# A change to a kernel

A Trainium2 kernel in Tile. Each change is traced through the code before it is run; then its result is given, and at the end why.

## The inputs

From the reference program:

~~~python
D_MODEL = 1024
BATCH = 1
SEQ = 256
DEPTH = 1
CHUNK = 64
D_MIX = 2 * D_MODEL
SSD_WIDTH = D_MIX // 2
SSD_HEAD_DIM = 64
SSD_HEADS = SSD_WIDTH // SSD_HEAD_DIM
SSD_GROUPS = 2
SSD_HPG = SSD_HEADS // SSD_GROUPS
SSD_STATE = 128
SSD_CONV = 4
SSD_CONV_CH = SSD_WIDTH + 2 * SSD_GROUPS * SSD_STATE
SC_WIDTH = D_MIX - SSD_WIDTH
SC_GROUP_DIM = 64
SC_GROUPS = SC_WIDTH // SC_GROUP_DIM
SC_CONV = 3
IN_COLS = SSD_WIDTH + SSD_CONV_CH + SSD_HEADS + 3 * SC_WIDTH
N_EXPERT_GROUPS = 4
EXPERTS_PER_GROUP = 8
N_EXPERTS = N_EXPERT_GROUPS * EXPERTS_PER_GROUP
TOP_K_IN_GROUP = 2
D_FF_EXPERT = D_MODEL // 2
EXPERT_BLOCK = 128
EPS = 1e-6
D_MIX_2 = D_MODEL
D_LRU = D_MIX_2 // 2
LRU_BLOCKS = 8
LRU_BLOCK = D_LRU // LRU_BLOCKS
CONV_WIDTH = 4
LRU_C = 8.0
GLA_HEADS = 4
GLA_DV = (D_MIX_2 - D_LRU) // GLA_HEADS
GLA_DK = GLA_DV // 2
GLA_K = GLA_HEADS * GLA_DK
GLA_V = GLA_HEADS * GLA_DV
GATE_RANK = 16
GATE_TAU = 16.0
D_FF = ((8 * D_MODEL // 3 + 255) // 256) * 256
def setup_inputs(seed=0):
    out = dict(first_inputs(seed))
    for name, value in second_inputs(seed + 1).items():
        if name != "x":
            out[name + "_2"] = value
    return out
def setup_inputs(seed=0):
    import zlib
    import numpy as np
    out = dict(_drawn_inputs(seed))
    spreads = {}
    factors = {'norm1_2': 2.931,
     'lru_ba_2': 42.729,
     'lru_bi_2': 33.63,
     'gla_b_alpha_2': 8.0,
     'gla_norm_2': 6.733,
     'norm2_2': 4.272,
     'final_norm_2': 7.755,
     'conv_b_2': 4.27}
    for name, (base, spread) in spreads.items():
        noise = np.random.default_rng([zlib.crc32(name.encode()), seed]).standard_normal(out[name].shape)
        drawn = base * np.exp(spread * noise) if base else spread * noise
        out[name] = __import__('jax').numpy.asarray(drawn.astype(out[name].dtype))
    for name, factor in factors.items():
        out[name] = (out[name] * factor).astype(out[name].dtype)
    return out
~~~

## The kernel

This version passes the check below. Parts that the changes do not touch are left out, as marked.

~~~python
from collections import deque
from contextlib import ExitStack
import concourse.bass as bass
import concourse.tile as tile
from concourse import mybir
from concourse._compat import with_exitstack
F32 = mybir.dt.float32
F32R = mybir.dt.float32r
I32 = mybir.dt.int32
BF16 = mybir.dt.bfloat16
AF = mybir.ActivationFunctionType
ALU = mybir.AluOpType
AX = mybir.AxisListType
PSUM = bass.MemoryType.PSUM
D = 1024
T = 256
NE = 32
CAP = 32
EPS = 1e-6
RING = 5
FAR = 1000
NF = 22
# ... lines 23 to 26 left out
class Rows:
# ... lines 28 to 30 left out
    def add(self, ap, count):
        self.items.append((self.n, count, ap))
# ... lines 33 to 35 left out
def kernel_body(ctx: ExitStack, tc: tile.TileContext, *aps, dbg=None, stage=9):
# ... lines 37 to 39 left out
    V, S, P, G = nc.vector, nc.scalar, nc.tensor, nc.gpsimd
# ... lines 41 to 43 left out
    const = ctx.enter_context(tc.tile_pool(name="const", bufs=1, reuse_waits="tile"))
    ring = ctx.enter_context(tc.tile_pool(name="ring", bufs=RING))
    split = ctx.enter_context(tc.tile_pool(name="split", bufs=1, reuse_waits="tile"))
    big = ctx.enter_context(tc.tile_pool(name="big", bufs=1, reuse_waits="tile"))
    ctx.enter_context(tc.manual_schedule())
    small = ctx.enter_context(tc.tile_pool(name="small", bufs=2))
    pa = ctx.enter_context(ExitStack())
    work = pa.enter_context(tc.tile_pool(name="pa", bufs=1, reuse_waits="tile"))
    x_in = A["x"].rearrange("o (a p) d -> p (o a) d", p=128)
    h = big.tile([128, 2, D], F32, name="h")
# ... lines 54 to 56 left out
    G.iota(iot, pattern=[[1, 128]], base=0, channel_multiplier=-1)
    ident = const.tile([128, 128], F32, name="ident")
    V.tensor_scalar(ident, iot, 0.0, None, op0=ALU.is_equal)
    identb = const.tile([128, 128], BF16, name="identb")
    V.tensor_scalar(identb, iot, 0.0, None, op0=ALU.is_equal)
    after = const.tile([128, 128], BF16, name="after")
    V.tensor_scalar(after, iot, 0.0, -1.0e30, op0=ALU.is_lt, op1=ALU.mult)
    strict = const.tile([128, 128], F32, name="strict")
    V.tensor_scalar(strict, iot, 0.0, None, op0=ALU.is_gt)
# ... lines 66 to 68 left out
    def gain_rows(nm, eng=None):
        t = big.tile([128, D], F32, name="gain", tag="gain", bufs=2)
        ap = A[nm]
        (eng or nc.sync).dma_start(t, bass.AP(tensor=ap.tensor, offset=ap.offset, ap=[[0, 128], [1, D]]))
# ... lines 73 to 107 left out
            return ring.tile(shape, F32, name="raw", tag="raw")
# ... lines 109 to 115 left out
    def raw_rows(ap, k0, n=4):
        t = raw_tile([128, 4, D])
# ... lines 118 to 137 left out
    G.iota(wfirst, pattern=[[-1, NE]], base=NE, channel_multiplier=0, allow_small_or_imprecise_dtypes=True)
    slots = const.tile([128, 128], F32, name="slots")
    G.iota(slots, pattern=[[1, 128]], base=-FAR, channel_multiplier=0, allow_small_or_imprecise_dtypes=True)
# ... lines 141 to 157 left out
    def rsqrt_of(v, y, tmp, steps=3):
        V.tensor_scalar(tmp.bitcast(I32), v.bitcast(I32), 1, None, op0=ALU.logical_shift_right)
        V.tensor_scalar(y.bitcast(I32), tmp.bitcast(I32), -1.0, MAGIC, op0=ALU.mult, op1=ALU.add)
        for _ in range(steps):
# ... lines 162 to 164 left out
    def token_rstd(src, scratch):
        ss = small.tile([128, 2], F32, name="ss")
        S.activation(scratch[:, 0, :], src[:, 0, :], AF.Square, accum_out=ss[:, 0:1])
        V.scalar_tensor_tensor(scratch[:, 1, :], src[:, 1, :], 1.0, src[:, 1, :], op0=ALU.mult, op1=ALU.mult,
                               accum_out=ss[:, 1:2])
        v = small.tile([128, 2], F32, name="v")
        V.tensor_scalar(v, ss, 1.0 / D, EPS, op0=ALU.mult, op1=ALU.add)
        y = small.tile([128, 2], F32, name="y")
        tmp = small.tile([128, 2], F32, name="tmp")
        rsqrt_of(v, y, tmp)
        return y
    def norm_rows(dst, src, gain):
        y = token_rstd(src, dst)
        for a in range(2):
            V.scalar_tensor_tensor(dst[:, a, :], src[:, a, :], y[:, a:a + 1], gain, op0=ALU.mult, op1=ALU.mult)
    HALF = [(a, n, slice(n * 512, (n + 1) * 512)) for a in range(2) for n in range(2)]
    def rstd_chain(v, y, t):
        V.tensor_scalar(t.bitcast(I32), v.bitcast(I32), 1, None, op0=ALU.logical_shift_right)
        V.tensor_scalar(y.bitcast(I32), t.bitcast(I32), -1.0, MAGIC, op0=ALU.mult, op1=ALU.add)
        V.tensor_scalar(v, v, -0.5, None, op0=ALU.mult)
        for _ in range(3):
            for a in range(2):
# ... lines 187 to 194 stand in the diff
                P.transpose(pt[:, kk, :], src[a][:, k * 128:(k + 1) * 128], ident)
            ks, ts = slice(4 * n, 4 * n + 4), slice(a * 128, (a + 1) * 128)
            S.activation(hi[:, ks, ts], pt, AF.Copy)
            V.tensor_tensor(lo[:, ks, ts], pt, hi[:, ks, ts].bitcast(F32), op=ALU.subtract)
    def across(y, dg):
        for a in range(2):
            V.tensor_scalar(dg[:, a, :], ident, y[:, a:a + 1], None, op0=ALU.mult)
# ... lines 202 to 207 stand in the diff
        lo = split.tile([128, 1024], F32R, name="lo", tag="lo", bufs=bufs)
        n = shape[0] * shape[1]
        hv = hi[:, :n].rearrange("p (a b) -> p a b", a=shape[0])
        lv = lo[:, :n].rearrange("p (a b) -> p a b", a=shape[0])
        S.activation(hv, src, AF.Copy)
        lo_on[0].tensor_tensor(lv, src, hv.bitcast(F32), op=ALU.subtract)
        return hv, lv
    def mm3(o, wh, wl, xh, xl, first, last):
        P.matmul(o, wh, xh, start=first, stop=False)
        P.matmul(o, wh, xl, start=False, stop=False)
        P.matmul(o, wl, xh, start=False, stop=last)
    due = {}
    cur = [0]
    def at(i, f, *args):
        due.setdefault(i, []).append((f, args))
    def later(n, f, *args):
        at(cur[0] + n, f, *args)
    pre = {}
    def at_pre(i, f, *args):
        pre.setdefault(i, []).append((f, args))
    def later_pre(n, f, *args):
        at_pre(cur[0] + n, f, *args)
    def run_units(units, ahead=2, ready=(), pool=lambda i: False):
        n = len(units)
        ready = list(ready)
        while len(ready) < min(ahead, n):
            ready.append(units[len(ready)][0]())
        prev = None
        for i in range(n):
            cur[0] = i
            lo_on[0] = G if pool(i + ahead) else V
            if len(ready) <= i + ahead < n:
                ready.append(units[i + ahead][0]())
            for f, args in pre.pop(i, []):
                f(*args)
            res = units[i][1](ready[i])
            ready[i] = None
            if prev:
                prev()
            for f, args in due.pop(i, []):
                f(*args)
            prev = (lambda f=units[i][2], r=res: f(r)) if units[i][2] else None
        lo_on[0] = V
        cur[0] = n
        if prev:
            prev()
        while due or pre:
            cur[0] = min([*due, *pre])
            for f, args in pre.pop(cur[0], []) + due.pop(cur[0], []):
                f(*args)
# ... lines 258 to 260 left out
    def softplus_parts(x, dst, u):
        S.activation(u, x, AF.Abs)
        S.activation(u, u, AF.Exp, scale=-1.0)
        for f in log1p_steps(u, dst):
            f()
    def conv_taps(dst, o, w, n):
        S.activation(dst, o, AF.Copy, scale=w(n - 1))
# ... lines 268 to 275 left out
    eloads.append((NE - 1, "d"))
    def load_expert():
        if eloads:
            e, m = eloads.popleft()
            t = EW[e, m] = raw_tile([128, 4, D] if m == "d" else [128, 8, 512])
            src = {"g": wg, "u": wu, "d": wd}[m][e].rearrange("(k p) c -> p k c", p=128)
            n = (4 if m == "d" else 8) // (4 if e == NE - 1 else 1)
            for k in range(0, t.shape[1], n):
                nc.sync.dma_start(t[:, k:k + n, :], src[:, k:k + n, :])
            if not eloads:
                more_raw(None, 0)
        elif skip:
            skip.pop()
# ... lines 289 to 292 left out
    R2 = {}
    loads2 = deque([("kq", 1024), ("lx", 0), ("v", 1536), ("lg", 512), ("g", 2048), (("wo", 0), 0), (("wo", 1), 0)])
    for c in range(11):
        loads2.append((("fi", c), 0))
        if c % 2 == 1:
            loads2.append((("fo", c // 2), 0))
    loads2.append((("fo", 5), 0))
    def load_next2():
        if loads2:
            nm, c0 = loads2.popleft()
            if nm[0] == "wo":
                R2[nm] = raw_rows(wo2, 4 * nm[1])
            elif nm[0] == "fo":
                R2[nm] = raw_rows(wfo, 4 * nm[1], min(4, NF - 4 * nm[1]))
            elif nm[0] == "fi":
                t = R2[nm] = raw_tile([128, 8, 2, 256])
                for i in range(2):
                    c0 = i * 128 * NF + nm[1] * 256
                    nc.sync.dma_start(t[:, :, i, :], wfi[:, c0:c0 + 256].rearrange("(k p) c -> p k c", p=128))
            elif nm == "kq":
                t = R2[nm] = raw_tile([128, 8, 512])
                for c in (256, 0):
                    nc.sync.dma_start(t[:, :, c:c + 256], wcols("w_in_2", c0 + c, 256))
            else:
                R2[nm] = raw_cols("w_in_2", c0)
# ... lines 318 to 321 left out
    hnh = work.tile([128, 8, T], F32R, name="hnh", tag="hnh")
    hnl = work.tile([128, 8, T], F32R, name="hnl", tag="hnl")
# ... lines 324 to 336 left out
    for _ in range(RING):
        load_next()
    with ExitStack() as pp:
        psp = pp.enter_context(tc.tile_pool(name="psA0", bufs=1, space=PSUM, reuse_waits="tile"))
        xn = work.tile([128, 2, D], F32, name="xn", tag="xdt")
        norm_rows(xn, h, gmix)
        to_channels([xn[:, a, :] for a in range(2)], lambda a, n: psp.tile([128, 4, 128], F32, name="tp", tag="tp", bufs=4), hnh, hnl)
    ps = psum_a.enter_context(tc.tile_pool(name="psA", bufs=1, space=PSUM, reuse_waits="tile"))
    sums = ps.tile([64, T], F32, name="sums")
    def col_unit(src, c0, after, m=128, tag="mm"):
# ... lines 347 to 353 stand in the diff
        return sp, mm, after
    dtx = work.tile([16, T], F32, name="dtx")
    ac = work.tile([16, T], F32, name="ac")
    ach = work.tile([64, T], F32R, name="ach")
    sel = work.tile([64, 16], F32R, name="sel")
    nega = work.tile([128, 16], F32, name="nega")
    tmaj = work.tile([128, 5, 16], F32, name="tmaj")
    ts32 = [work.tile([128, 2, 16], F32, name=f"ts{i}") for i in range(3)]
    V.memset(ach.bitcast(F32), 0.0)
    V.memset(sel.bitcast(F32), 0.0)
    for r in (0, 32):
        V.tensor_copy(sel[r:r + 16, :], ident[:16, :16])
    def turned(dst_shape, rows):
        n = rows.shape[0]
        pt = ps.tile(dst_shape, F32, name="tp", tag="tp")
# ... lines 369 to 371 left out
    def turned_back(tok, n):
        pt = ps.tile([16, T], F32, name="tp", tag="tp")
# ... lines 374 to 378 left out
    def dt_a():
        S.activation(nega, alog, AF.Exp)
        V.tensor_copy(ts32[0], turned([128, 2, 16], dtx))
        later(1, dt_b)
    def dt_b():
        softplus_parts(ts32[0], ts32[1], ts32[2])
        later(1, dt_c)
    def dt_c():
# ... lines 387 to 389 left out
        later(1, dt_d)
    def dt_d():
        pt = turned_back(ts32[2], 16)
        for b in range(2):
            s = slice(b * 128, (b + 1) * 128)
            V.tensor_tensor_scan(ac[:, s], ones[:16], pt[:, s], 0.0, op0=ALU.mult, op1=ALU.add)
        later(1, dt_e)
    def dt_e():
        S.activation(ach[0:16, :], ac, AF.Copy)
# ... lines 399 to 403 left out
    def turn_rows(rows, cols, r0, n):
        tr = ps.tile([128, 128], F32, name="tp", tag="tp")
        P.transpose(tr[:, :n], rows[r0:r0 + n, :], ident[r0:r0 + n, r0:r0 + n])
        V.tensor_copy(cols[:, r0:r0 + n], tr[:, :n])
    def after_xbc(dst, t):
        def f(o):
            acc = work.tile([128, T], F32, name="cacc", bufs=2)
            conv_taps(acc, o, lambda j: cols1[:, c_cw + 12 * j + t:c_cw + 12 * j + t + 1], 4)
            later(1, lambda: S.activation(dst, acc, AF.Silu, bias=cols1[:, c_cb + t:c_cb + t + 1]))
# ... lines 413 to 416 left out
    def do_cb(g):
        p = ps.tile([128, 384], F32, name="tp", tag="tp")
        P.matmul(p[:, 0:256], bc[:, g, 0:128], bc[:, 2 + g, :], start=True, stop=True)
        P.matmul(p[:, 256:384], bc[:, g, 128:256], bc[:, 2 + g, 128:256], start=True, stop=True)
        S.activation(cb[:, g, :], p, AF.Copy)
    xdt = {}
    def do_xdt(j):
        if j == 0:
            xdt["t"] = work.tile([128, 2, D], F32, name="xdt", tag="xdt")
        p = ps.tile([128, 2, 128], F32, name="tp", tag="tp")
# ... lines 427 to 433 left out
    def do_decay(j):
        e = work.tile([128, 2, 384], F32, name="ed", bufs=3)
        for i in range(2):
# ... lines 437 to 441 left out
            P.matmul(p[:, 0:128], identb, after, start=False, stop=False)
            P.matmul(p[:, 256:384], identb, after, start=False, stop=True)
            for b, r in enumerate((2, 4, 3)):
                s = slice(b * 128, (b + 1) * 128)
# ... lines 446 to 449 left out
    def do_y(j):
        e = E.pop(j)
        p = ps.tile([128, T], F32, name="yp", tag="yp")
        for i in range(2):
            c = slice(j * 128 + i * 64, j * 128 + (i + 1) * 64)
# ... lines 455 to 457 left out
    def do_ysq(j):
        sq = work.tile([128, T], F32, name="sq", bufs=3)
        S.activation(sq, xs[:, j, :], AF.Square)
# ... lines 461 to 465 left out
        later(1, sm)
    def after_z(j):
        def f(o):
# ... lines 469 to 471 left out
            later(1, do_ysq, j)
# ... lines 473 to 476 left out
    def rows_rstd(src, n, c, key):
        v = work.tile([16, T], F32, name="rr" + key)
        sst[key] = v
        S.activation(v[:n], src, AF.Copy, scale=1.0 / c)
        def mid():
            V.tensor_scalar(ts32[0][:, :, :n], turned([128, 2, 16], v[:n])[:, :, :n], EPS, None, op0=ALU.add)
            rsqrt_of(ts32[0][:, :, :n], ts32[1][:, :, :n], ts32[2][:, :, :n])
        def end():
            S.activation(v[:n], turned_back(ts32[1], n)[:n], AF.Copy)
        later(1, mid)
        later(2, end)
    def do_ssd_scale(g):
        p = ps.tile([128, T], F32, name="tp", tag="tp")
# ... lines 490 to 493 left out
    def make_selb():
        sst["selb"] = selb = work.tile([16, D], F32, name="selb", tag="bc")
        G.tensor_copy(selb.rearrange("p (h c) -> p h c", h=16),
# ... lines 497 to 506 left out
    def after_c(j):
        def f(o):
            if j % 4 == 0:
                scc["t"] = work.tile([128, 4, T], F32, name="scc", tag="scc")
            S.activation(scc["t"][:, j % 4, :], o, AF.Copy)
# ... lines 512 to 514 left out
    def after_v(j):
        def f(o):
            u = scc["t"][:, j % 4, :]
            V.tensor_tensor(u, u, o, op=ALU.mult)
            later(1, conv_taps, sc[:, j, :], u,
# ... lines 520 to 523 left out
    def after_b(j):
        def f(o):
            V.tensor_tensor(sc[:, j, :], sc[:, j, :], o, op=ALU.mult)
            later(1, do_scsq, j)
# ... lines 528 to 530 left out
    def do_scsq(j):
        sq = work.tile([128, T], F32, name="sq", bufs=3)
        S.activation(sq, sc[:, j, :], AF.Square)
# ... lines 534 to 537 left out
        later(1, sm)
    def src(nm):
        return lambda: R[nm]
    gains = []
    units = [col_unit(src("bc"), t * 128, after_xbc(bc[:, t, :], 8 + t)) for t in range(4)]
    units.append(col_unit(lambda: wdt, 0, after_dt, m=16))
    units += [col_unit(src(f"xs{t // 4}"), (t % 4) * 128, after_xbc(xs[:, t, :], t)) for t in range(8)]
    for hf in range(2):
        for nm, mk in (("c", after_c), ("v", after_v), ("b", after_b)):
            units += [col_unit(src(f"{nm}{hf}"), i * 128, mk(hf * 4 + i)) for i in range(4)]
    units += [col_unit(src(f"z{j // 4}"), (j % 4) * 128, after_z(j)) for j in range(8)]
# ... lines 549 to 552 left out
    at(15, lambda: G.tensor_tensor(wr, wr, cols2[:, c_nffn:c_nffn + 8].unsqueeze(2).to_broadcast([128, 8, 36]),
                                   op=ALU.mult))
    at(16, lambda: gains.append(gain_rows("norm_ffn")))
# ... lines 556 to 569 left out
    po, yhi = {}, {}
    ylo = {}
    def split_rows(m, g):
        if g == 0:
            yhi[m] = work.tile([128, 8, T], F32R, name="yhi", tag=("hnh", "xdt")[m])
            if m == 0:
                lo = work.tile([128, 8, T], F32R, name="ylo", tag="hnl")
                ylo[0, 0], ylo[0, 1] = lo[:, 0:4, :], lo[:, 4:8, :]
        if m == 1:
            ylo[1, g] = work.tile([128, 4, T], F32R, name="ylo", tag=("scc", "bc")[g])
        js = slice(4 * g, 4 * g + 4)
# ... lines 581 to 602 stand in the diff
    korder = list(range(8, 16)) + list(range(8))
    units += [row_unit(k, i) for i, k in enumerate(korder)]
    early = []
    for j in range(2):
        at(len(units) - 2 + j, lambda j=j: early.append(piece_split(0, j)))
    run_units(units)
    pa.close()
    c2 = ctx.enter_context(tc.tile_pool(name="c2", bufs=1, reuse_waits="tile"))
    wa2 = c2.tile([128, 4, 64], F32, name="wa2")
    wi2 = c2.tile([128, 4, 64], F32, name="wi2")
    wal = c2.tile([16, 256], F32, name="wal")
# ... lines 614 to 616 left out
    def block2_consts():
# ... lines 618 to 623 left out
        t1_, t2_ = [small.tile([128, 4], F32, name=f"lam{i}") for i in range(2)]
# ... lines 625 to 628 left out
        gains.append(gain_rows("final_norm", nc.gpsimd))
        V.tensor_tensor(gc, cols2[:, c_fn:c_fn + 8], cols2[:, c_n1:c_n1 + 8], op=ALU.mult)
    moe = ExitStack()
    mo = moe.enter_context(tc.tile_pool(name="mo", bufs=1, reuse_waits="tile"))
    xn = mo.tile([128, 2, D], F32, name="xnf")
    rkm = mo.tile([128, 2, NE], F32, name="rkm")
    gt = mo.tile([128, 2, NE], F32, name="gtd")
    cnti = mo.tile([1, NE], I32, name="cnti")
    cmax = mo.tile([1, 1], I32, name="cmax")
    mx_stack = ExitStack()
    mx = mx_stack.enter_context(tc.tile_pool(name="mx", bufs=1, reuse_waits="tile"))
    mr_stack = ExitStack()
    more_raw(mr_stack.enter_context(tc.tile_pool(name="mr", bufs=1, reuse_waits="tile")), 2)
    for _ in range(2):
        load_expert()
    XS = {}
    hT = mx.tile([128, 8, T], F32, name="hT", tag="xse", bufs=2)
# ... lines 646 to 655 stand in the diff
            for kk in range(4):
                P.transpose(pt[:, kk, :], h[:, a, n * 512 + kk * 128:n * 512 + (kk + 1) * 128], ident)
            d = hT[:, 4 * n:4 * n + 4, a * 128:(a + 1) * 128]
            if a:
                V.tensor_copy(d, pt)
            else:
                S.activation(d, pt, AF.Copy)
        G.tensor_tensor(xn[:, a, :], h[:, a, :], gffn, op=ALU.mult)
    for a in range(2):
        for k in range(8):
            P.matmul(L[:, a, :], hT[:, k, a * 128:(a + 1) * 128], wr[:, k, :], start=(k == 0), stop=(k == 7))
# ... lines 667 to 673 left out
    sq = big.tile([128, D], F32, name="gain", tag="gain", bufs=2)
    for a in range(2):
        S.activation(sq, h[:, a, :], AF.Square, accum_out=ss[:, a:a + 1])
    def rstd_steps():
        v = small.tile([128, 2], F32, name="v")
        y = small.tile([128, 2], F32, name="y")
        t = small.tile([128, 2], F32, name="t")
        c = [slice(a, a + 1) for a in range(2)]
        steps = [lambda: V.tensor_scalar(v, ss, 1.0 / D, EPS, op0=ALU.mult, op1=ALU.add),
# ... lines 683 to 685 left out
        for _ in range(3):
# ... lines 687 to 707 left out
    gl = L[:, :, 0:4]
# ... lines 709 to 714 left out
    chain = first_max(gl, 4, mg, og)
# ... lines 716 to 724 left out
    for i, f in enumerate(chain):
        f()
        if i >= 6 and steps:
            steps.pop(0)()
            if not steps:
                for n in range(2):
                    for a in range(2):
                        x = xn[:, a, n * 512:(n + 1) * 512]
                        S.activation(x, x, AF.Copy, scale=rs[:, a:a + 1])
    ex, d, gw = t1(4, "ex"), t1(1, "d"), t1(1, "gw")
    def gates():
# ... lines 736 to 738 left out
        for a in range(2):
            S.activation(ex[:, a, :], ex[:, a, :], AF.Exp, scale=rs[:, a:a + 1], accum_out=gw[:, a, :])
            S.activation(d[:, a, :], d[:, a, :], AF.Exp, scale=rs[:, a:a + 1])
        g1, g2 = t1(1, "g1"), t1(1, "g2")
        V.tensor_scalar(g1, d, 1.0, None, op0=ALU.add)
        V.tensor_tensor(g1, g1, gw, op=ALU.mult)
        V.reciprocal(g1, g1)
        V.tensor_tensor(g2, g1, d, op=ALU.mult)
# ... lines 747 to 751 left out
    with ExitStack() as pp:
# ... lines 753 to 765 left out
        def slots_turn(g):
# ... lines 767 to 770 left out
            S.activation(c, p, AF.Copy)
# ... lines 772 to 778 left out
        V.tensor_tensor(ex, gl, bcl(mg, 4), op=ALU.subtract)
        V.tensor_tensor(d, m2, m1, op=ALU.subtract)
        HS = {}
        def gather(g, hf):
            if g == 0:
                p = ps.tile([128, 4, 128], F32, name="gp", tag="mm", bufs=3)
            else:
                p = ps.tile([128, 4, 128], F32, name="gp", tag="gp")
            for kk in range(4):
                k = 4 * hf + kk
                for a in range(2):
                    P.matmul(p[:, kk, :], xn[:, a, k * 128:(k + 1) * 128], OT[g][:, a, :], start=(a == 0),
                             stop=(a == 1))
            ks = slice(4 * hf, 4 * hf + 4)
# ... lines 793 to 795 left out
            src = p.rearrange("p k (e c) -> p k e c", e=4)
            S.activation(xv[:, :, :, 0:32], src, AF.Copy)
            V.tensor_tensor(xv[:, :, :, 32:64], src, xv[:, :, :, 0:32].bitcast(F32), op=ALU.subtract)
        P1, PY = {}, {}
        def piece(e, j):
            x0 = 64 * (e % 4)
            def mm(w):
# ... lines 803 to 811 left out
            return (lambda: piece_split(e, j)), mm, None
        def evac(e, i):
            t = mx.tile([64, 512], F32, name=f"p1s{i}")
            S.activation(t, P1[e, i], AF.Copy)
            P1[e, i] = t
        def turn(e):
            p = ps.tile([128, 4, 64], F32, name="p2", tag="p2")
            for i in range(2):
                t = P1.pop((e, i))
# ... lines 821 to 826 left out
        def down(e, f):
            if e % 4 == 0 and f == 0:
                PY[e // 4] = [ps.tile([128, 512], F32, name=f"py{n}") for n in range(2)]
            r = slice(32 * (e % 4), 32 * (e % 4) + 32)
# ... lines 831 to 836 left out
        def y_out(g):
            yh = split.tile([128, D], F32R, name="hi", tag="hi", bufs=4)
            yl = split.tile([128, D], F32R, name="lo", tag="lo", bufs=4)
            gs = CT[g][1]
            for n in range(2):
                ns = slice(n * 512, (n + 1) * 512)
                S.activation(yh[:, ns], PY[g][n], AF.Copy, scale=gs)
                V.scalar_tensor_tensor(yl[:, ns], PY[g][n], gs, yh[:, ns].bitcast(F32), op0=ALU.mult, op1=ALU.subtract)
            ysb[g] = yh, yl
        def combine(g, a, n, tag=("pc", 2)):
            p = ps.tile([128, 512], F32, name="pc", tag=tag[0], bufs=tag[1])
            ns = slice(n * 512, (n + 1) * 512)
            for i in range(2):
                P.matmul(p, CT[g][0][:, a, :], ysb[g][i][:, ns], start=(i == 0), stop=(i == 1))
            V.tensor_tensor(h[:, a, ns], h[:, a, ns], p, op=ALU.add)
        def overflow():
            mr_stack.close()
            over = nc.values_load(cmax[0:1, 0:1], min_val=0, max_val=T)
            with tc.If(over > CAP), ExitStack() as ov:
                op_ = ov.enter_context(tc.tile_pool(name="ov", bufs=1))
                ow = ov.enter_context(tc.tile_pool(name="ow", bufs=2))
                def block(e, base):
# ... lines 859 to 902 left out
                    for n in range(2):
                        ns = slice(n * 512, (n + 1) * 512)
# ... lines 905 to 910 left out
                    for a in range(2):
                        for n in range(2):
                            ns = slice(n * 512, (n + 1) * 512)
# ... lines 914 to 922 left out
        X2, early2 = {}, []
        def pools2():
            hn = ctx.enter_context(tc.tile_pool(name="hn", bufs=1, side="right", reuse_waits="tile"))
            X2["pool"] = ExitStack()
            xc = X2["pool"].enter_context(tc.tile_pool(name="xc", bufs=1, side="right", reuse_waits="tile"))
            X2["hi"], X2["lo"] = [hn.tile([128, 8, T], F32R, name=f"hn{i}") for i in "hl"]
            X2["g"] = xc.tile([128, 2, D], F32, name="g2")
            X2["x"] = xc.tile([128, 512], F32, name="junk2")
            X2["sh"], X2["sg"] = [small.tile([128, 2, 2], F32, name=f"s{i}") for i in "hg"]
# ... lines 932 to 941 left out
        def last_turned(g):
            c = CT[g][0].rearrange("p a t -> p (a t)")
            hi, lo = X2["hi"], X2["lo"]
# ... lines 945 to 972 left out
        ps = pp.enter_context(tc.tile_pool(name="psE", bufs=1, space=PSUM, reuse_waits="tile"))
# ... lines 974 to 1007 left out
        run_units([piece(e, j) for e in range(NE) for j in range(8)], ready=early)
# ... lines 1009 to 1014 left out
    with ExitStack() as pc:
        hnh, hnl = X2["hi"], X2["lo"]
        gains += [gain_rows("norm2_2", nc.gpsimd), gain_rows("final_norm_2", nc.gpsimd)]
        mix = ExitStack()
        mw = mix.enter_context(tc.tile_pool(name="mw", bufs=1, reuse_waits="tile"))
        rsb = mw.tile([128, T], F32, name="rsb")
        v4, y4, t4 = [small.tile([128, 4], F32, name=f"w{i}") for i in range(3)]
        v1, v2, y1, y2, t2 = v4[:, 0:2], v4[:, 2:4], y4[:, 0:2], y4[:, 2:4], t4[:, 0:2]
        dg = mw.tile([128, 2, 128], F32, name="dg", tag="sq2", bufs=2)
# ... lines 1024 to 1036 left out
        ps = psm.enter_context(tc.tile_pool(name="psC", bufs=1, space=PSUM, reuse_waits="tile"))
        def buf(name, tag=None, dt=F32):
            return mw.tile([128, 4, T], dt, name=name, tag=tag or name)
        SCALE = 4
# ... lines 1041 to 1056 left out
        def more_bufs():
            nonlocal al, s2, vt
            X2["pool"].close()
            mw2 = mix.enter_context(tc.tile_pool(name="mw2", bufs=1, side="right", reuse_waits="tile"))
            al, s2, vt = [mw2.tile([128, 4, T], F32, name=n, tag=n) for n in ("al", "s2", "vt")]
            vt = vt.rearrange("p (a c) t -> p a (c t)", a=2)
# ... lines 1063 to 1083 left out
            p = ps.tile([128, 2, T], F32, name="tp", tag="tq")
# ... lines 1085 to 1098 left out
        def lru_u():
            S.activation(s2, s2, AF.Sqrt)
            G.tensor_tensor(s2, s2, ix, op=ALU.mult)
# ... lines 1102 to 1104 left out
        def after_lg(t):
            def f(o):
                nonlocal gl
                if t == 0:
                    gl = X2["mw2"].tile([128, 4, T], F32, name="gl", tag="gl")
                V.tensor_tensor(gl[:, t, :], o, rsb, op=ALU.mult)
# ... lines 1111 to 1113 left out
        def lru_gelu():
            S.activation(gl, gl, AF.Gelu_apprx_tanh)
        def lru_out(t):
            if t == 0:
                act["lh"], act["ll"] = [X2["mw2"].tile([128, 4, T], F32R, name="l" + n, tag=n) for n in ("al", "s2")]
            V.tensor_tensor(gl[:, t, :], gl[:, t, :], rg[:, t, :], op=ALU.mult)
            S.activation(act["lh"][:, t, :], gl[:, t, :], AF.Copy)
        def lru_lo(t):
            V.tensor_tensor(act["ll"][:, t, :], gl[:, t, :], act["lh"][:, t, :].bitcast(F32), op=ALU.subtract)
# ... lines 1123 to 1126 left out
        Z = {}
        def after_z(o):
            V.tensor_tensor(zs, o[:16], rsb[:16], op=ALU.mult)
            later_pre(1, zf)
        def zf():
            Z["p"] = p = ps.tile([128, 2, T], F32, name="tp", tag="tp")
            for j in range(2):
                P.matmul(p[:, j, :], wal[:, j * 128:(j + 1) * 128], zs, start=True, stop=True)
            later(0, zexp)
        def zexp():
# ... lines 1137 to 1139 left out
            S.activation(zu, zu, AF.Exp, scale=-1.0)
            poly = log1p_steps(zu, za)
            def steps(n):
                for _ in range(n):
                    poly.pop(0)()
                if poly:
                    later(1, steps, 2)
                else:
                    later(1, la)
            later(1, steps, 4)
        def la():
# ... lines 1151 to 1156 left out
            later(2, lambda: [S.activation(za, za, AF.Exp, scale=1.0 / 16),
                              S.activation(eb.unsqueeze(3), be, AF.Exp, scale=1.0 / 16)])
            later(2, kq_decay)
# ... lines 1160 to 1163 left out
        def after_k(j):
            return lambda o: V.tensor_tensor(kd[:, j, :], o, rsb, op=ALU.mult)
        def after_q(j):
            def f(o):
                V.scalar_tensor_tensor(qs[:, j, :], o, 0.125, rsb, op0=ALU.mult, op1=ALU.mult)
# ... lines 1169 to 1171 left out
        def k_turn():
            p = ps.tile([128, 2, 256], F32, name="tp", tag="tp")
# ... lines 1174 to 1177 left out
            later(0, V.tensor_copy, Z["kdt"], p)
        def v_unit(i):
            def sp():
                return hilo(R2["v"][:, 2 * i:2 * i + 2, :], (2, 512))
            def mm(w):
                if i == 0:
                    Z["v"] = [ps.tile([128, 512], F32, name="op", tag="op", bufs=2) for _ in range(2)]
                for a in range(2):
                    ts = slice(a * 128, (a + 1) * 128)
                    for kk in range(2):
                        k = 2 * i + kk
                        P.matmul(Z["v"][a], hnh[:, k, ts], w[0][:, kk, :], start=(k == 0), stop=False)
                        P.matmul(Z["v"][a], hnh[:, k, ts], w[1][:, kk, :], start=False, stop=False)
                        P.matmul(Z["v"][a], hnl[:, k, ts], w[0][:, kk, :], start=False, stop=(k == 7))
            def af(_):
                for a in range(2):
                    S.activation(vt[:, a, :], Z["v"][a], AF.Copy, scale=y2[:, a:a + 1])
                load_next2()
            return sp, mm, af if i == 3 else None
        st = [None] + [mw.tile([128, 2, 128], F32, name=f"st{c}") for c in range(1, 4)]
        sT = {}
        def update(c):
            r = slice((c % 2) * 64, (c % 2) * 64 + 64)
            p = ps.tile([128, 2, 128], F32, name="tp", tag="tp")
            for hd in range(4):
                o0 = (hd % 2) * 64
                P.matmul(p[o0:o0 + 64, hd // 2, :], Z["kdt"][r, c // 2, hd * 64:(hd + 1) * 64],
                         vt[r, c // 2, hd * 128:(hd + 1) * 128], start=True, stop=True)
# ... lines 1206 to 1212 left out
            later(0, fin)
        def scores(a):
            sT[a] = mw.tile([128, 4, 128], F32, name="sT", tag=("zu", "za")[a])
            ts = slice(a * 128, (a + 1) * 128)
            for s in range(2):
                p = ps.tile([128, 2, 128], F32, name="sc", tag=("tq", "ss")[s])
                r = slice(s * 64, s * 64 + 64)
                for j in range(2):
                    P.matmul(p[:, j, :], kd[r, j, ts], qs[r, j, ts], start=True, stop=True)
                later(0, lambda p=p, s=s: V.tensor_tensor(sT[a][:, s::2, :], p,
                                                          diag[:, None, :].to_broadcast([128, 2, 128]), op=ALU.mult))
        def after_g(hd):
            def f(o):
                if hd % 2 == 0:
                    Z["sg", hd // 2] = mw.tile([128, 2, T], F32, name="sg", tag=("wab0", "wab1")[hd // 2])
                V.tensor_tensor(Z["sg", hd // 2][:, hd % 2, :], o, rsb, op=ALU.mult)
# ... lines 1229 to 1234 left out
        def og_gate():
            for i in range(2):
                o = Z["og", i]
                G.tensor_tensor(o, o, Z["sg", i], op=ALU.mult)
        def attend(hd):
            if hd % 2 == 0:
                Z["og", hd // 2] = mw.tile([128, 2, T], F32, name="og", tag=("zb", "kd")[hd // 2])
            r = slice((hd % 2) * 64, (hd % 2) * 64 + 64)
            j = hd // 2
            p = ps.tile([128, T], F32, name="op", tag="op", bufs=2)
            for a in range(2):
                P.matmul(p[:, a * 128:(a + 1) * 128], vt[:, a, hd * 128:(hd + 1) * 128], sT[a][:, hd, :],
# ... lines 1247 to 1251 left out
            def evac():
                S.activation(sq, p, AF.Square)
                V.tensor_scalar(Z["og", hd // 2][:, hd % 2, :], p, cols2[:, c_gn:c_gn + 1], None, op0=ALU.mult)
            def sums_():
                if hd == 0:
                    Z["ss"] = ps.tile([4, T], F32, name="ss", tag="ss")
                P.matmul(Z["ss"], col4[:, 3 - hd:7 - hd], sq, start=(hd == 0), stop=(hd == 3))
            later(0, evac)
            later_pre(1, sums_)
        n3 = [mw.tile([128, 2, 4], F32, name=f"n{i}") for i in range(3)]
        def gla_norm0():
            Z["nv"] = mw.tile([4, T], F32, name="nv", tag="zs")
            S.activation(Z["nv"], Z["ss"], AF.Copy, scale=1.0 / 128)
        def gla_norm1():
            p = ps.tile([128, 2, 4], F32, name="tp", tag="tp")
            for b in range(2):
                P.transpose(p[:, b, :], Z["nv"][:, b * 128:(b + 1) * 128], ident[:4, :4])
            def fin():
                V.tensor_scalar(n3[0], p, EPS, None, op0=ALU.add)
                rsqrt_of(*n3)
            later(0, fin)
        def gla_norm2():
            p = ps.tile([4, T], F32, name="tp", tag="tp")
            for b in range(2):
                P.transpose(p[:, b * 128:(b + 1) * 128], n3[1][:, b, :], ident)
            later(0, lambda: S.activation(Z["nv"], p, AF.Copy))
        def gla_scale(i):
            Z["bn", i] = p = ps.tile([128, 2, T], F32, name="bn", tag=("tp", "tq")[i])
            for n in range(2):
                hd = 2 * i + n
                P.matmul(p[:, n, :], ident[:4, hd:hd + 1].to_broadcast([4, 128]), Z["nv"], start=True, stop=True)
        def gla_split(i):
            o = Z["og", i]
            V.tensor_tensor(o, o, Z["bn", i], op=ALU.mult)
            if i == 0:
                act["gh"] = buf("gh", "xf", F32R)
            hi = act["gh"][:, 2 * i:2 * i + 2, :]
            lo = mw.tile([128, 2, T], F32R, name="gl_", tag=("zu", "za")[i])
            S.activation(hi, o, AF.Copy)
# ... lines 1291 to 1315 stand in the diff
        def src2(nm):
            return lambda: R2[nm]
        def from_scale(f):
            return lambda o: at(SCALE, f, o)
        units = [col_unit(lambda: wz2, 0, from_scale(after_z), m=16, tag="ss")]
        units += [col_unit(src2("kq"), 256 + j * 128, from_scale(after_k(j))) for j in range(2)]
        units += [col_unit(src2("kq"), j * 128, after_q(j), tag=("mm", "op")[j]) for j in range(2)]
        units += [col_unit(src2("lx"), t * 128, after_lx(t)) for t in range(4)]
        units += [v_unit(i) for i in range(4)]
        units += [col_unit(src2("lg"), t * 128, after_lg(t)) for t in range(4)]
        units += [col_unit(src2("g"), t * 128, after_g(t)) for t in range(4)]
        units += [row_unit2(i) for i in range(8)]
        at_pre(13, k_turn)
        at_pre(13, scores, 0)
        at_pre(14, scores, 1)
        for c in range(3):
            at_pre(14 + c, update, c)
        for hd in range(4):
# ... lines 1334 to 1340 stand in the diff
            at_pre(23 + i, gla_scale, i)
            at(23 + i, gla_split, i)
        for t in range(4):
            at(14 + t // 2, lru_exp, t)
        at(16, lru_q)
        at(17, lru_u)
        for t in range(4):
            at(18 + t // 2, lru_scan, t)
            at(19 + t // 2, lru_out, t)
            at(20 + t // 2, lru_lo, t)
        at(18, lru_gelu)
        at(1, scales2)
        at_pre(SCALE, lambda: across_mm(dg, rsb, ps.tile([128, T], F32, name="rsp", tag="tq")))
        at(SCALE, rows2_)
        at(5, more_bufs)
        at(3, masks)
        early3 = []
# ... lines 1358 to 1369 stand in the diff
        late = pc.enter_context(tc.tile_pool(name="late", bufs=1, reuse_waits="tile"))
        xn = late.tile([128, 2, D], F32, name="xn3")
        rsb = late.tile([128, T], F32, name="rsb3")
        dg = late.tile([128, 2, 128], F32, name="dg3")
        junk = late.tile([128, 512], F32, name="junk")
        def squares():
            for a, n, ns in HALF:
                S.activation(junk, h[:, a, ns], AF.Square, accum_out=X2["sh"][:, a, n:n + 1])
        def mean_rstd():
            V.tensor_tensor(v1, X2["sh"][:, :, 0], X2["sh"][:, :, 1], op=ALU.add)
            V.tensor_scalar(v1, v1, 1.0 / D, EPS, op0=ALU.mult, op1=ALU.add)
            rstd_chain(v1, y1, t2)
        squares()
        with ExitStack() as pp:
            ps = pp.enter_context(tc.tile_pool(name="psF", bufs=1, space=PSUM, reuse_waits="tile"))
            sgf, actf = {}, {}
            def gate_unit(f):
                def after(o):
                    t = sgf[f] = late.tile([128, T], F32, name="sgf", bufs=3)
                    V.tensor_tensor(t, o, rsb, op=ALU.mult)
# ... lines 1390 to 1418 stand in the diff
            units = []
            for f in range(NF):
                units += [gate_unit(f), up_unit(f)]
# ... lines 1422 to 1442 stand in the diff
        'lru_wi_2', 'lru_bi_2', 'lru_lambda_2', 'gla_w_alpha_2', 'gla_b_alpha_2', 'gla_norm_2', 'w_out_2',
        'norm2_2', 'w_ffn_in_2', 'w_ffn_out_2', 'final_norm_2']
_OUTS = [((1, 256, 1024), 'float32')]
def kernel(**inputs):
    import numpy as _np
    import concourse.bacc as _bacc
    import concourse.tile as _tile
    from concourse import mybir as _mybir
    from concourse.bass_utils import run_bass_kernel_spmd as _run
    nc = _bacc.Bacc("TRN2", target_bir_lowering=False, num_devices=1)
    arrays, args = {}, []
    for name in _INS:
        a = _np.ascontiguousarray(inputs[name])
        arrays[f"in_{name}_dram"] = a
        args.append(nc.dram_tensor(f"in_{name}_dram", a.shape, _mybir.dt.from_np(a.dtype), kind="ExternalInput").ap())
    for i, (shape, dtype) in enumerate(_OUTS):
        dt = _mybir.dt.from_np(_np.dtype(dtype))
        args.append(nc.dram_tensor(f"out_{i}_dram", shape, dt, kind="ExternalOutput").ap())
# ... lines 1461 to 1464 left out
~~~

## The check

Each version is built for the chip and then run in the instruction-level simulator with its race detector on. The run must end, and the outputs must be finite and agree with the reference within bounds. A version can fail by a data race, a semaphore race, a deadlock, NaN or inf, wrong values, a read of memory that it has not written, or a refusal by the build. The simulator fills memory that was never written with NaN and refuses most reads of bytes that still belong to an earlier tile. Tile gives a tile its slot at its first write; tiles of one tag take their slots in the order in which the code first writes them, while other ready work may be reordered; a deadlock over slots is found when the kernel is built.

## Change 1, to the kernel above

~~~diff
--- before.py
+++ after.py
@@ -187,8 +187,8 @@
                 c = slice(a, a + 1)
                 V.scalar_tensor_tensor(t[:, c], y[:, c], y[:, c], v[:, c], op0=ALU.mult, op1=ALU.mult)
             V.scalar_tensor_tensor(y, t, 1.5, y, op0=ALU.add, op1=ALU.mult)
-    def to_channels(src, tiles, hi, lo):
-        for a, n, _ in HALF:
+    def to_channels(src, tiles, hi, lo, quarters=((0, 0), (0, 1), (1, 0), (1, 1))):
+        for a, n in quarters:
             pt = tiles(a, n)
             for kk in range(4):
                 k = 4 * n + kk
@@ -202,6 +202,22 @@
     def across_mm(dg, dst, p):
         P.matmul(p, ones, dg.rearrange("p a b -> p (a b)"), start=True, stop=True)
         S.activation(dst, p, AF.Copy)
+    def row_products(po, i, n, act, w, held, hold, order, done=None):
+        held.append((act, w))
+        if n - hold <= i < n - 1:
+            return
+        for a, j in order:
+            ts, ns = slice(a * 128, (a + 1) * 128), slice(j * 512, (j + 1) * 512)
+            for m, ((yh, yl), (wh, wl)) in enumerate(held):
+                end = i == n - 1 and m == len(held) - 1
+                P.matmul(po[a, j], yh[:, ts], wh[:, 0, ns], start=(i == 0), stop=False)
+                P.matmul(po[a, j], yh[:, ts], wl[:, 0, ns], start=False, stop=False)
+                P.matmul(po[a, j], yl[:, ts], wh[:, 0, ns], start=False, stop=end)
+            if i == n - 1 and done:
+                done(a, j)
+        held.clear()
+    A_MAJOR = [(0, 0), (0, 1), (1, 0), (1, 1)]
+    N_MAJOR = [(0, 0), (1, 0), (0, 1), (1, 1)]
     lo_on = [V]
     def hilo(src, shape, bufs=4):
         hi = split.tile([128, 1024], F32R, name="hi", tag="hi", bufs=bufs)
@@ -347,7 +363,7 @@
         def sp():
             return hilo(src()[:, :, c0:c0 + m], (8, m))
         def mm(w):
-            o = ps.tile([128, T], F32, name="mm", tag=tag, bufs={"mm": 3, "op": 2}.get(tag, 1))
+            o = ps.tile([128, T], F32, name="mm", tag=tag, bufs={"mm": 3, "op": 2, "pp": 2}.get(tag, 1))
             for k in range(8):
                 mm3(o[:m], w[0][:, k, :], w[1][:, k, :], hnh[:, k, :], hnl[:, k, :], k == 0, k == 7)
             return o
@@ -581,22 +597,19 @@
         src = (xs, sc)[m][:, js, :]
         S.activation(yhi[m][:, js, :], src, AF.Copy)
         V.tensor_tensor(ylo[m, g], src, yhi[m][:, js, :].bitcast(F32), op=ALU.subtract)
+    held = []
+    def add_rows(a, n):
+        ns = slice(n * 512, (n + 1) * 512)
+        V.tensor_tensor(h[:, a, ns], h[:, a, ns], po[a, n], op=ALU.add)
     def row_unit(k, i):
         def sp():
             return hilo(R[k // 4][:, k % 4:k % 4 + 1, :], (1, D))
         def mm(w):
-            wh, wl = w
-            yh, yl = yhi[k // 8][:, k % 8, :], ylo[k // 8, k % 8 // 4][:, k % 4, :]
             if i == 0:
                 for a, n, tag, bufs in ((0, 0, "acb", 2), (0, 1, "acb", 2), (1, 0, "yp", 1), (1, 1, "mm", 3)):
                     po[a, n] = ps.tile([128, 512], F32, name="po", tag=tag, bufs=bufs)
-            for a in range(2):
-                ts = slice(a * 128, (a + 1) * 128)
-                for n in range(2):
-                    ns = slice(n * 512, (n + 1) * 512)
-                    P.matmul(po[a, n], yh[:, ts], wh[:, 0, ns], start=(i == 0), stop=False)
-                    P.matmul(po[a, n], yh[:, ts], wl[:, 0, ns], start=False, stop=False)
-                    P.matmul(po[a, n], yl[:, ts], wh[:, 0, ns], start=False, stop=(i == 15))
+            row_products(po, i, 16, (yhi[k // 8][:, k % 8, :], ylo[k // 8, k % 8 // 4][:, k % 4, :]), w, held, 2, A_MAJOR,
+                         add_rows)
             if i % 4 == 3:
                 load_next()
         return sp, mm, None
@@ -646,10 +659,6 @@
     gffn = gains[0]
     ss = small.tile([128, 2], F32, name="ss")
     L = ps.tile([128, 2, 36], F32, name="L", tag="acb", bufs=2)
-    for a in range(2):
-        for n in range(2):
-            ns = slice(n * 512, (n + 1) * 512)
-            V.tensor_tensor(h[:, a, ns], h[:, a, ns], po[a, n], op=ALU.add)
     for a in range(2):
         for n in range(2):
             pt = ps.tile([128, 4, 128], F32, name="tp", tag=("mm", "tp", "mm", "yp")[2 * a + n], bufs=(3, 1, 3, 1)[2 * a + n])
@@ -1291,25 +1300,29 @@
             V.tensor_tensor(lo, o, hi.bitcast(F32), op=ALU.subtract)
             act[i] = hi, lo
         po = {}
-        def rows_mm(k, n_k, a_hi, a_lo, w, tags=None):
-            wh, wl = w
+        def rows_mm(k, n_k, act_, w, tags, hold, order, done):
             if k == 0:
                 for i, (a, n, _) in enumerate(HALF):
                     po[a, n] = ps.tile([128, 512], F32, name="po", tag=tags[i], bufs=3 if tags[i] == "mm" else 2)
-            for a in range(2):
-                ts = slice(a * 128, (a + 1) * 128)
-                for n in range(2):
-                    ns = slice(n * 512, (n + 1) * 512)
-                    P.matmul(po[a, n], a_hi[:, ts], wh[:, 0, ns], start=(k == 0), stop=False)
-                    P.matmul(po[a, n], a_hi[:, ts], wl[:, 0, ns], start=False, stop=False)
-                    P.matmul(po[a, n], a_lo[:, ts], wh[:, 0, ns], start=False, stop=(k == n_k - 1))
+            row_products(po, k, n_k, act_, w, held, hold, order, done)
+        TURN3 = {(0, 1): [(0, 0)], (1, 1): [(1, 0), (0, 1), (1, 1)]}
+        def mixed(a, n):
+            ns = slice(n * 512, (n + 1) * 512)
+            if not x3:
+                x3.extend(X2["mw2"].tile([128, D], F32, name="x3", tag=t) for t in ("gl", "vt"))
+            V.tensor_tensor(h[:, a, ns], h[:, a, ns], po[a, n], op=ALU.add)
+            (V if a else G).tensor_tensor(x3[a][:, ns], h[:, a, ns], gains[2][:, ns], op=ALU.mult)
+            for b in TURN3.get((a, n), ()):
+                to_channels(x3, lambda a, n: ps.tile([128, 4, 128], F32, name="tp", tag=("tp", "tq", "ss", "mm")[2 * a + n],
+                                                     bufs=(1, 1, 1, 3)[2 * a + n]), hnh, hnl, [b])
+        x3 = []
         def row_unit2(k):
             def mm(w):
                 if k < 4:
                     hi, lo = [act[n][:, k, :] for n in ("lh", "ll")]
                 else:
                     hi, lo = [t[:, k % 2, :] for t in act[k // 2 - 2]]
-                rows_mm(k, 8, hi, lo, w, ("op", "op", "mm", "mm"))
+                rows_mm(k, 8, (hi, lo), w, ("op", "op", "mm", "mm"), 2, N_MAJOR, mixed)
                 if k % 4 == 3:
                     load_next2()
             return (lambda: hilo(R2["wo", k // 4][:, k % 4:k % 4 + 1, :], (1, D))), mm, None
@@ -1334,7 +1347,7 @@
             at_pre(17 + hd // 2, attend, hd)
         at(19, gla_norm0)
         at_pre(20, gla_norm1)
-        at_pre(21, gla_norm2)
+        at_pre(22, gla_norm2)
         at(21, g_silu)
         at(22, og_gate)
         for i in range(2):
@@ -1358,12 +1371,6 @@
         for j in range(2):
             at(len(units) - 2 + j, lambda j=j: early3.append(hilo(R2["fi", 0][:, :, j, 0:128], (8, 128))))
         run_units(units, ready=early2, pool=lambda i: i in (4, 6, 7, 8, 9, 10, 11, 12))
-        x3 = [X2["mw2"].tile([128, D], F32, name="x3", tag=n) for n in ("gl", "vt")]
-        for a, n, ns in HALF:
-            V.tensor_tensor(h[:, a, ns], h[:, a, ns], po[a, n], op=ALU.add)
-            (V if a else G).tensor_tensor(x3[a][:, ns], h[:, a, ns], gains[2][:, ns], op=ALU.mult)
-        to_channels(x3, lambda a, n: ps.tile([128, 4, 128], F32, name="tp", tag=("tp", "tq", "ss", "mm")[2 * a + n],
-                                             bufs=(1, 1, 1, 3)[2 * a + n]), hnh, hnl)
         psm.close()
         mix.close()
         dump("x3", h)
@@ -1390,29 +1397,45 @@
                     def silu():
                         S.activation(t, t, AF.Silu)
                         G.tensor_tensor(t, t, rsb, op=ALU.mult)
-                    later(1, silu)
-                return col_unit(lambda: R2["fi", f // 2][:, :, 0, :], (f % 2) * 128,
-                                after if f else lambda o: later(1, after, o))
+                    (later(1, silu) if f else silu())
+                return col_unit(lambda: R2["fi", f // 2][:, :, 0, :], (f % 2) * 128, after if f > 1 else lambda o: at(SCALE, after, o),
+                                tag="pp" if f == 2 else "mm")
             def up_unit(f):
                 def after(o):
-                    later(1, gated, o)
+                    at(max(cur[0] + 1, SCALE + 1 + f), gated, o)
                     if f % 2 == 1:
                         load_next2()
                 def gated(o):
                     t = sgf.pop(f)
                     V.tensor_tensor(t, t, o, op=ALU.mult)
                     later(1, act_split, f, t)
-                return col_unit(lambda: R2["fi", f // 2][:, :, 1, :], (f % 2) * 128,
-                                after if f else lambda o: later(1, after, o))
+                return col_unit(lambda: R2["fi", f // 2][:, :, 1, :], (f % 2) * 128, after, tag="pp" if f == 1 else "mm")
             def act_split(f, t):
                 hi = late.tile([128, T], F32R, name="ah", bufs=5)
                 lo = late.tile([128, T], F32R, name="al", bufs=5)
                 S.activation(hi, t, AF.Copy)
                 V.tensor_tensor(lo, t, hi.bitcast(F32), op=ALU.subtract)
                 actf[f] = hi, lo
+            o_ap = out.rearrange("o (a p) d -> p (o a) d", p=128)
+            fs = [[small.tile([128, 1], F32, name=f"f{a}{i}") for i in range(4)] for a in range(2)]
+            def final(a, n):
+                ns = slice(n * 512, (n + 1) * 512)
+                x, (s0, s1, v, y) = xn[:, a, :], fs[a]
+                V.tensor_tensor(h[:, a, ns], h[:, a, ns], po[a, n], op=ALU.add)
+                S.activation(junk, h[:, a, ns], AF.Square, accum_out=(s0, s1)[n])
+                (V if a and n else G).tensor_tensor(x[:, ns], h[:, a, ns], gains[3][:, ns], op=ALU.mult)
+                if n:
+                    V.tensor_tensor(v, s0, s1, op=ALU.add)
+                    V.tensor_scalar(v, v, 1.0 / D, EPS, op0=ALU.mult, op1=ALU.add)
+                    S.activation(v, v, AF.Sqrt)
+                    V.reciprocal(y, v)
+                    S.activation(x[:, 0:512], x[:, 0:512], AF.Copy, scale=y)
+                    nc.scalar.dma_start(o_ap[:, a, 0:512], x[:, 0:512])
+                    V.tensor_scalar(x[:, 512:], x[:, 512:], y, None, op0=ALU.mult)
+                    nc.sync.dma_start(o_ap[:, a, 512:], x[:, 512:])
             def out_unit(f):
                 def mm(w):
-                    rows_mm(f, NF, *actf.pop(f), w, ("po", "po", "pp", "pp"))
+                    rows_mm(f, NF, actf.pop(f), w, ("po", "po", "pp", "pp"), 3, A_MAJOR, final)
                     if f % 4 == 3:
                         load_next2()
                 return (lambda: hilo(R2["fo", f // 4][:, f % 4:f % 4 + 1, :], (1, D))), mm, None
@@ -1422,21 +1445,9 @@
                 if f >= 3:
                     units.append(out_unit(f - 3))
             units += [out_unit(NF - 3), out_unit(NF - 2), out_unit(NF - 1)]
-            at(0, lambda: [mean_rstd(), across(y1, dg)])
-            at_pre(2, lambda: across_mm(dg, rsb, ps.tile([128, T], F32, name="rsp", tag="rsp")))
-            run_units(units, ready=early3)
-            for a, n, ns in HALF:
-                V.tensor_tensor(h[:, a, ns], h[:, a, ns], po[a, n], op=ALU.add)
-                G.tensor_tensor(xn[:, a, ns], h[:, a, ns], gains[3][:, ns], op=ALU.mult)
-            squares()
-            mean_rstd()
-        o_ap = out.rearrange("o (a p) d -> p (o a) d", p=128)
-        for a, n, ns in HALF:
-            if n == 0:
-                S.activation(xn[:, a, ns], xn[:, a, ns], AF.Copy, scale=y1[:, a:a + 1])
-            else:
-                V.tensor_scalar(xn[:, a, ns], xn[:, a, ns], y1[:, a:a + 1], None, op0=ALU.mult)
-            (nc.scalar if n == 0 else nc.sync).dma_start(o_ap[:, a, ns], xn[:, a, ns])
+            at(1, lambda: [mean_rstd(), across(y1, dg)])
+            at_pre(SCALE, lambda: across_mm(dg, rsb, ps.tile([128, T], F32, name="rsp", tag="rsp")))
+            run_units(units, ready=early3, pool=lambda i: i in (3, 4))
 _INS = ['x', 'norm_mix', 'w_in', 'ssd_conv_w', 'ssd_conv_b', 'dt_bias', 'a_log', 'd_skip', 'ssd_norm',
         'sc_conv_w', 'sc_norm', 'w_out', 'norm_ffn', 'w_router_group', 'w_router_expert', 'w_gate', 'w_up',
         'w_down', 'final_norm', 'norm1_2', 'w_in_2', 'conv_w_2', 'conv_b_2', 'lru_wa_2', 'lru_ba_2',
~~~

### Trace

1. Hunks in order.
 - `to_channels` takes a `quarters` list.
 - `row_products` is new: it holds the last `hold` row units and flushes them quarter by quarter, calling `done`.
 - `col_unit` knows tag `pp` with 2 bufs.
 - Block 1 rows use it with hold 2. `add_rows` replaces the later add loop over `h`.
 - Block 2 rows use it with hold 2. `mixed` adds, multiplies by the gain and transposes inside the last row unit (tags tp, tq, ss, mm; SBUF tags gl, vt).
 - `gla_norm2` moves from pre 21 to pre 22.
 - The old x3 block goes.
 - In the last stage scale work waits for `SCALE`, units u1 and g2 use `pp`, `final` is new with eight `fs` tiles, and hold is 3.
 - The tail is replaced; `mean_rstd` moves to 1, `across_mm` to pre 4, and GpSimd gets the lo splits of units 3 and 4.

2. `row_products` by number. With n=16 and hold=2, `n - hold <= i < n - 1` is true only at i=14. Trips 0 to 13 flush one entry, so `start=(i == 0)` meets one entry and each bank's first matmul alone starts its group. At i=15 `held` has two entries, and `end` holds only for m=1, giving one stop per bank. With n=8, trip 6 is held. With n=22, trips 19 and 20 are held and 21 flushes three. Every product is issued once, and `held.clear()` empties the list for the next stage. The four quarters lie in four different banks, so one `start` clears no other group's bits, which the Trainium skill's PSUM page makes the danger.

3. Do held weights outlive their split slots (hi and lo, 4 each)? Block 1: at i=14 `early` 0 is split after row 15 was, so the order is rows 12, 13, 14, 15, early 0. It takes row 12's slot, already multiplied. Early 1 comes after the flush and takes row 13's. Block 2 has the same shape: early3 0 at unit 27 takes unit 25's slot, early3 1 takes 26's after the flush at 28. Last stage: the order is u21, out18, out19, out20, out21. Out21 is split while out19 is current and takes u21's slot, whose matmuls are already emitted. No allocation waits on a matmul still to come.

4. Held activations: `ah` and `al` have 5 slots. Act 21 takes act 16's slot, and out16 flushed long before. Act 21 exists in time: u21's `after` runs at out18, `gated` at out19, `act_split` at out20, and out21 reads it next. Closed.

5. Block 1 adds: `add_rows` runs after each quarter's stop. po sits in acb, acb, yp, mm; L (acb) and the transposes into mm and yp come later in code, and L and the one into yp wait on the add's read. `h` is complete before the router transposes. That removed loop loses nothing.

6. Block 2, `mixed`. Units number 1+2+2+4+4+4+4+8 = 29, so the last row is unit 28. `x3` takes gl and vt there. gl is last read by `lru_lo` at 21; vt by `attend` at 18. Both shapes are 4096 bytes per partition. N_MAJOR gives (0,0), (1,0), (0,1), (1,1). After (0,1), quarter (0,0) is transposed: x3[0] columns 0 to 511 were written in the first call. After (1,1), quarters (1,0), (0,1), (1,1) follow; all are written. GpSimd multiplies only SBUF operands.

7. PSUM for those transposes: tp and tq last held the `bn` tiles, read by `gla_split` at 23 and 24. ss held the norm sums. mm has three slots; po[1,0] and po[1,1] hold two, and the (1,1) transpose takes the third, last used by the unit at 20, whose `after` ran at 21. None waits on a later PE instruction. hnh and hnl are overwritten after the g units, the last column units to read them.

8. `gla_norm2` at pre 22: n3 is complete from `fin` at 20. Its `later(0, ...)` goes into due 22, so `Z["nv"]` is copied before `gla_scale` 0 at pre 23 reads it. `gla_split` 0 at 23 precedes unit 25, its first user. Closed.

9. Last stage PSUM: mm 3 + po 2 + pp 2 + rsp 1 = 8 banks, exactly the eight. Slots: g0, u0, g1 fill mm; u1 and g2 fill pp. rsb is made at pre 4. Due 4 runs `after` for g0 and g1. At unit 5 u2 takes g0's slot, read at 4. At unit 6 g3 takes g1's, read at 4. At unit 7 u3 takes u0's, read by `gated` at max(3, 5) = 5. Unit 8 (out0) opens po: pp's first slot was u1's, read at max(5, 6) = 6; its second was g2's, read at 5. Would PE wait on something behind it? Each reader is emitted earlier and depends on `across_mm` at pre 4, earlier on the PE queue. There is no cycle.

10. Order of the sgf values: f=0 has silu inside due 4, gated at 5, split at 6, used at 8. f=1: silu 5, gated 6, split 7, used at 11. f=2: after 5, silu 6, gated 7, split 8. f=3: after 7, silu 8, gated 9. `sgf` has three slots; t3 at 7 takes t0's, finished at 6. rsb is never read before pre 4, and y1 and dg are made at 1.

11. The GpSimd lo splits of units 3 and 4 read the ring tile and `hv`, both SBUF. `early3` matches units 0 and 1: the gate and up halves, columns 0 to 127.

12. `final`: A_MAJOR gives n=0 then n=1 for each a, so s0 and s1 are both written before the sum. v becomes mean plus EPS, Sqrt on ScalarE, reciprocal on VectorE: the form that the Trainium skill's ScalarE page advises for rsqrt. Both halves of x are written before scaling. gains[3] is final_norm_2, appended after norm_ffn, final_norm and norm2_2. po is read only by VectorE. Each DMA covers its own 512 columns; Tile orders it after the scaling. `fs` adds 8 tags x 2 x 32 = 512 bytes per partition, a small growth; the full total cannot be formed from the printed lines.

13. Weighing: no fault was found. The riskiest access is the borrowed pp banks for u1 and g2, closed by `at(max(cur[0] + 1, SCALE + 1 + f), gated, o)`, which reads u1 at 6 before out0 opens po at 8. The remaining doubt is SBUF space and left-out lines. The forecast is a pass.

Verdict before the run: it passes the check (chance of passing: 87 in 100).

### Result

The version passed the check.

## Why change 1 passed

A near version deadlocked:

~~~text
DeadlockException: Deadlock detected!
Tile sgf_7884 (needed by I-7885, InstTensorTensor from kernel.py::1396) is waiting for a slot of tag 'sgf' (without tag= or offset=, a tile's tag is its name) of pool 'late' (bufs=3); all of that tag's slots are held by sgf_7781, sgf_7783, sgf_7814.
Tile raw_8084 (needed by I-8085, InstDMACopy from kernel.py::327) is waiting for a slot of tag 'raw' (without tag= or offset=, a tile's tag is its name) of pool 'ring' (bufs=5); all of that tag's slots are held by raw_7407, raw_7478, raw_7583, raw_7779, raw_7911.
[cut]
~~~

From that version to this one:

~~~diff
--- before.py
+++ after.py
@@ -1398,5 +1398,5 @@
                         S.activation(t, t, AF.Silu)
                         G.tensor_tensor(t, t, rsb, op=ALU.mult)
-                    later(1 if f else 0, silu)
+                    (later(1, silu) if f else silu())
                 return col_unit(lambda: R2["fi", f // 2][:, :, 0, :], (f % 2) * 128, after if f > 1 else lambda o: at(SCALE, after, o),
                                 tag="pp" if f == 2 else "mm")
~~~

The gate of `f == 0` is where the near version broke. Its `after` is queued by `at(SCALE, after, o)`, so it runs inside the loop `for f, args in due.pop(i, [])` at i = 4. That list has already left `due`.

In the near version `later(1 if f else 0, silu)` then made a fresh `due[4]`, which no later trip pops. Only the closing `while due or pre` runs it, after every unit. The first `sgf` tile therefore keeps an accessor at the very end of the code.

The message fits: the three slots are held by `sgf_7781`, `sgf_7783` and `sgf_7814`. The fourth tile, `sgf_7884`, waits at an InstTensorTensor, which fits `V.tensor_tensor(t, o, rsb, op=ALU.mult)` of gate 3. It needs the first slot, whose last user is the postponed `silu`, emitted later. The `raw` wait is likely a consequence.

In this version `(later(1, silu) if f else silu())` emits the activation and the multiply at once in trip 4. `gated` for f = 0 follows at 5 and `act_split` at 6, so the slot is free when gate 3 writes at 7. The rule comes from the code of `run_units`, with the slot wait from the message.

On a chip. No chip run of this version is shown, and a pass in the simulator leaves that open.

The trace in hindsight. The forecast was right. Step 10 decided it: "f=0 has silu inside due 4", with t0 finished at 6 and t3 written at 7; both recount correctly. It did not ask what a zero-delay entry queued inside the popped list would do, and step 13 named the pp banks as the riskiest access instead; that check also holds (u1 read at 6, g2 at 5, out0 at 8). One remark in step 12 is false: the Trainium skill's ScalarE page advises VectorE's reciprocal followed by a Sqrt ACTIVATE, while `final` takes the Sqrt first and the reciprocal after; the two orders give the same function, so the forecast does not rest on it. The result settles the SBUF space doubt left open in steps 12 and 13 as far as the build goes, and the doubt about left-out lines for the check.

To carry over. When work is moved into callbacks run from a list already popped for this trip, check that nothing inside queues to that same list for the same trip (a `pre` callback that queues to `due` with `later(0, ...)` is still run in its trip): such an entry runs only at the final drain, and its tile keeps its slot until then.
